# A change to a kernel

A Trainium2 kernel in raw Bass. Each change is traced through the code before it is run; then its result is given, and at the end why.

## The inputs

From the reference program:

~~~python
D_MODEL = 1024
BATCH = 1
SEQ = 256
DEPTH = 2
GRID_W = 64
CTX_LEN = 256
N_MIXERS = 4
EPS = 1e-6
ROPE_THETA = 10000.0
Q_BLOCK = 128
FNET_GROUPS = 8
FNET_GROUP_DIM = D_MODEL // FNET_GROUPS
DIFF_HEAD_DIM = 64
DIFF_HEADS = D_MODEL // (2 * DIFF_HEAD_DIM)
HGRN_EXPAND = 128
HGRN_HEADS = D_MODEL // HGRN_EXPAND
HGRN_HEAD_V = D_MODEL // HGRN_HEADS
HGRN_FORGET_DIM = HGRN_HEADS * HGRN_EXPAND
HGRN_CHUNK = 64
GQA_HEAD_DIM = 128
GQA_Q_HEADS = D_MODEL // GQA_HEAD_DIM
GQA_KV_HEADS = 2
GQA_GROUP = GQA_Q_HEADS // GQA_KV_HEADS
D_FF = -(-8 * D_MODEL // (3 * 256)) * 256
N_FNET_LAYERS = len(range(0, DEPTH, N_MIXERS))
N_DIFF_LAYERS = len(range(1, DEPTH, N_MIXERS))
N_HGRN_LAYERS = len(range(2, DEPTH, N_MIXERS))
N_GQA_LAYERS = len(range(3, DEPTH, N_MIXERS))
DEPTH_2 = 1
D_MIX = D_MODEL
D_LRU = D_MIX // 2
LRU_HEADS = 8
LRU_HEAD_DIM = D_LRU // LRU_HEADS
CONV_WIDTH = 4
LRU_C = 8.0
D_GLA = D_MIX - D_LRU
GLA_HEADS = 4
GLA_DV = D_GLA // GLA_HEADS
TOP_K = 2
def setup_inputs(seed=0):
    out = dict(first_inputs(seed))
    for name, value in second_inputs(seed + 1).items():
        if name != "x":
            out[name + "_2"] = value
    return out
def setup_inputs(seed=0):
    import zlib
    import numpy as np
    out = dict(_drawn_inputs(seed))
    spreads = {}
    factors = {'diff_q_gain': 3.458,
     'diff_k_gain': 4.78,
     'lru_br_2': 18.485,
     'lru_bi_2': 3.961,
     'gla_ba_2': 8.0,
     'b_coarse_2': 8.0,
     'b_fine_2': 8.0,
     'diff_subln_gain': 2.671}
    for name, (base, spread) in spreads.items():
        noise = np.random.default_rng([zlib.crc32(name.encode()), seed]).standard_normal(out[name].shape)
        drawn = base * np.exp(spread * noise) if base else spread * noise
        out[name] = __import__('jax').numpy.asarray(drawn.astype(out[name].dtype))
    for name, factor in factors.items():
        out[name] = (out[name] * factor).astype(out[name].dtype)
    return out
~~~

## The kernel

This version passes the check below. Parts that the changes do not touch are left out, as marked.

~~~python
import math
from contextlib import ExitStack
import numpy as np
import concourse.bass as bass
from concourse import mybir
F32 = mybir.dt.float32
F32R = mybir.dt.float32r
I32 = mybir.dt.int32
U32 = mybir.dt.uint32
ALU = mybir.AluOpType
ACT = mybir.ActivationFunctionType
AX = mybir.AxisListType.X
P = 128
D = 1024
KC = 8
L = 256
L2 = 512
DFF = 2816
FC = DFF // P
# ... lines 20 to 25 stand in the diff
RING2 = 18
SMALL_SLOT, TMP_SLOT = 17, 16
# ... lines 28 to 53 left out
NSM = 0
# ... lines 55 to 58 left out
DIN = (0, 4, 1, 5, 2, 6, 3, 7, 8, 9, 10, 11)
WIN = (0, 1, 4, 5, 6, 7, 2, 3, 8, 9)
SPLIT = [("fnet", b) for b in range(4)]
for _l in range(2):
    SPLIT += [("fin", _l, b) for b in range(22)] + [("fout", _l, half, kb) for half in range(2) for kb in range(6)]
    if _l == 0:
# ... lines 65 to 77 stand in the diff
for _m, _t in enumerate(SPLIT):
    STREAM.append(_t)
    if 1 <= _m - _first <= 24:
# ... lines 81 to 92 stand in the diff
        MOE += [(name, 2 * _p + i, kh) for name in ("eg", "eu") for kh in range(2) for i in range(2)]
    if _p >= 1:
        MOE += [("ed", 2 * _p - 2 + i, half) for half in range(2) for i in range(2)]
EARLY = {("win", WIN[5]): 0, ("win", WIN[6]): 1}
STREAM = [x for t in STREAM for x in [t] + ([MOE[EARLY[t]]] if t in EARLY else [])] + MOE[len(EARLY):]
# ... lines 98 to 105 stand in the diff
    what, b, _ = UNITS[u]
    return ("din", b if what == "q" else 4 + b)
class Signal:
    def __init__(self, sem, events):
        self.sem, self.value, self.count, self.total = sem, {}, 0, len(events)
# ... lines 111 to 113 left out
    def at(self, *name):
        return self.sem, self.value[name]
    def up(self, *name):
        self.count += 1
        assert self.value[name] == self.count, name
        return self.sem, 1
# ... lines 120 to 123 left out
        self.sem, self.count = sem, 0
    def up(self):
        self.count += 1
        return self.sem, 1
    def now(self):
        return self.sem, self.count
def program(nc, wblk, cols_d, cons_d, small_d, wa2_d, xin_d, xnat_d, dft_d, rope_d, out_d):
    ctx = ExitStack()
    with ctx:
# ... lines 133 to 136 left out
        def signal(name, events):
            return Signal(sem(name), events)
# ... lines 139 to 144 left out
        rst = sb("rst", [P, 2, L2])
# ... lines 146 to 148 left out
        pick = sb("pick", [P, 2, 32])
        tiny = sb("tiny", [P, 256])
# ... lines 151 to 153 left out
        def own(name, shape, dt=F32):
            g = nc.sbuf_tensor(name, shape, dt)
            stage.append(g)
            return g.__enter__()
# ... lines 158 to 171 left out
        FN = (L2, L)
        FH, FHID, FHSP, FSIL = [], [], [], []
        NSP = (2, 4)
        stage_sum = []
        def ffn_memory(layer):
            n = FN[layer]
            FH.append((own(f"Hh{layer}", [P, KC, n], F32R), own(f"Hl{layer}", [P, KC, n], F32R)))
            FHID.append(own(f"hid{layer}", [P, FC, L2]))
            FHSP.append(own(f"hsp{layer}", [P, NSP[layer], 2, n], F32R))
# ... lines 181 to 186 stand in the diff
        A4 = own("heads4", [P, 4, 2, L], F32R)
# ... lines 188 to 212 left out
        bank = [twin[i // 2][:, (i % 2) * 512:(i % 2 + 1) * 512] for i in range(8)]
# ... lines 214 to 221 left out
        cact = part(small, NSM, 2, KC, 32)
# ... lines 223 to 242 left out
        eps = lcol[:, 60:61]
        ident, ones = con("ident"), con("ones")
        LAT, CX = (0, L), (L, L2)
        NORM_N = (L2, L2, L2, L, L, L, L)
        NORM_SQ = (None, chunks(FHID[0]), part(att, 0, KC, L2), part(att, 2048, KC, L), narrow(FHID[1]), sq5, xg[:, 0, :, :])
        NORM_STREAMS = ((LAT, CX), (LAT, CX), (LAT, CX), (LAT,), (LAT,), (LAT,), (LAT,))
# ... lines 249 to 256 left out
        NORM_DST = (None, FH[0], AH, FH[1], XH, hM, hM)
        SUM_BANK = (None, 5, 3, 5, 3, 5, 4)
# ... lines 259 to 267 left out
        FILL = [14, 15, SMALL_SLOT, 7, 8, 9, 10, 11, 12, 13, 6, TMP_SLOT] + [(NPRE + i) % RING for i in range(RING)] + [4, 5]
        slots, landings, uses, earlier = {}, {}, {}, {}
        for n, tag in enumerate(STREAM):
            slot = FILL[MOE.index(tag) % RING2] if tag in MOE else sum(t not in MOE for t in STREAM[:n]) % RING
            slots[n], earlier[n], uses[slot] = slot, uses.get(slot, (None, 0))[0], (tag, uses.get(slot, (None, 0))[1] + 1)
            landings[n] = uses[slot][1]
        def landed(tag):
            n = PLACE[tag]
            return s_ring[slots[n]], 16 * landings[n]
        def block_of(tag):
            slot = slots[PLACE[tag]]
            if slot == SMALL_SLOT:
# ... lines 280 to 287 stand in the diff
            return block_of(SPLIT[m])[:, r], whi[:, m % 2, r], wlo[:, m % 2, r]
        events = []
        for m, t in enumerate(SPLIT):
            if t[0] in ("fnet", "fin"):
                mine = [[t + (0,)], [t + (1,)]]
            elif t[0] == "fout":
                kn = 4 if t[3] < 5 else 2
                mine = [[t[:3] + (4 * t[3] + kk,)] for kk in range(kn)]
                if t[1:] == (1, 1, 5):
                    mine = [[]]
                if t[3] == 5:
                    mine[-1:] = [[("fend",) + t[1:3] + (q,)] for q in range(4)]
            elif t[0] == "din" and t[1] < 4:
                mine = [[t + (0,)]]
            elif t[0] == "din":
                mine = [[t + (0,)], [t + (1,)]]
            elif t == ("wout", 3):
                mine = [[t + (0,)], [t]]
            else:
                mine = [[t]]
            mine[-1].append(("done", m))
            events += mine
        s_wmm = signal("weight_products", events)
        s_cond = signal("conditions_ready", [("c0",), ("c2",)])
# ... lines 312 to 322 stand in the diff
        def modulated(layer, s, chunk6):
# ... lines 324 to 329 left out
        s_root = signal("roots", [(r,) for r in range(1, 7)])
        triples = [(r, c, s) for r in (1, 2, 3, 4, 6) for c in range(KC) for s in range(len(NORM_STREAMS[r]))]
        s_ny = signal("normed", triples)
        s_nh = signal("normed_high", [t for t in triples if t[0] < 6])
        s_nl = signal("normed_low", [t for t in triples if 1 <= t[0] < 5])
# ... lines 335 to 435 left out
        d_sil = signal("d_gates", [(x, f) for x in range(NE) for f in range(4)])
# ... lines 437 to 442 stand in the diff
        zflat = Z.rearrange("p c s n -> p (c s n)")
# ... lines 444 to 537 left out
        def expert_block(tag):
            return block_of(tag).rearrange("p (k c) -> p k c", k=4)
# ... lines 540 to 553 stand in the diff
            def room(n):
                slot = slots[n]
                if slot == SMALL_SLOT:
                    e.wait_ge(*s_xp.at("wi", 1))
# ... lines 558 to 563 stand in the diff
                    e.wait_ge(*s_xv.end())
# ... lines 565 to 604 left out
        def pe(e):
            def warm(n, b):
                constants_only(e, n, b)
            def ada_rows(n, ks):
                layer, s = SETS[n]
                for k in ks:
                    tag = ("ada", layer, s, k)
                    w = block_of(tag)
                    e.wait_ge(*landed(tag))
                    if k == 0 and n:
                        e.wait_ge(*s_arow.at(n - 1))
                        if n == 1:
# ... lines 617 to 623 stand in the diff
                e.wait_ge(*s_arow.at(n - 1))
# ... lines 625 to 630 stand in the diff
                if n:
# ... lines 632 to 659 left out
            def turn_tokens(q):
                for t2 in range(2):
                    b = bank[TURN_BANK[t2, q]]
                    for k in range(4):
# ... lines 664 to 674 stand in the diff
            def mm3(out, w, x, start, stop, swap=False):
                for n, (i, j) in enumerate(((0, 0), (0, 1), (1, 0))):
# ... lines 677 to 720 left out
            for c in range(KC):
# ... lines 722 to 734 left out
                if c in MODS:
                    ada_rows(*MODS[c])
                if c == 1:
# ... lines 738 to 744 stand in the diff
                last = len(NORM_STREAMS[2 * layer + 1]) - 1
# ... lines 746 to 748 left out
                first = [parts(("fin", layer, 0), KC), None]
                for what, k in FIRST_PAIRS:
                    if first[what] is None:
# ... lines 752 to 757 stand in the diff
                        t = mm3(bank[2 * what + m][:, 0:n], [w[:, k, m * P:(m + 1) * P] for w in first[what]], [x[:, k, 0:n] for x in H],
                                k == 0, k == KC - 1)
                        if k == KC - 1:
                            t.then_inc(*s_wmm.up("fin", layer, what, m))
# ... lines 762 to 764 left out
                for bp in range(1, 11):
                    for what in range(2):
                        ws = parts(("fin", layer, 2 * bp + what), KC)
# ... lines 768 to 922 left out
            def first_units():
                ws = {}
                for u, k in FIRST_UNITS:
# ... lines 926 to 930 left out
                    if u == 0:
                        e.wait_ge(*s_nl.at(2, k, 1))
                    for m in range(2):
                        t4 = 2 * pr + m
                        for n, (i, j) in enumerate(((0, 0), (0, 1), (1, 0))):
                            t = e.matmul(bank[u][:, m * 256:(m + 1) * 256], AH[i][:, k, t4 * P:(t4 + 1) * P], ws[tag][j][:, k, :],
                                         start=k == 0 and m == 0 and n == 0, stop=k == KC - 1 and n == 2, skip_group_check=True)
# ... lines 938 to 950 stand in the diff
                if u == 10:
# ... lines 952 to 983 left out
                attention_out(c, range(4, KC))
# ... lines 985 to 995 stand in the diff
            def project(n, ms=range(2)):
                b = WIN[n]
                i = bank[n % 3]
                ws = parts(("win", b), KC)
                if n >= 3:
                    e.wait_ge(*s_xa.at("in", WIN[n - 3]))
# ... lines 1002 to 1079 left out
            def mixer_out(b, ks):
# ... lines 1081 to 1098 left out
                    if b == 3 and m == 0:
                        t.then_inc(*s_wmm.up("wout", 3, 0))
# ... lines 1101 to 1108 stand in the diff
                if k % 2 == 0:
                    low_quarter(("win", 0), k // 2)
                e.wait_ge(*s_nl.at(4, k, 0))
# ... lines 1112 to 1118 left out
            t.then_inc(*s_wmm.up("win", 0))
# ... lines 1120 to 1122 left out
                t = e.matmul(bank[3][:, m * L:(m + 1) * L], wa2[:, m * P:(m + 1) * P], glr[0:16, :], start=True, stop=True)
            t.then_inc(*s_xp.up("z"))
# ... lines 1125 to 1131 stand in the diff
            keys_turn()
# ... lines 1133 to 1332 left out
            def up(p):
                for i in range(2):
                    x = 2 * p + i
                    e.wait_ge(*d_selv.at(x))
                    e.wait_ge(*d_cta.at("comb"))
                    if p:
                        e.wait_ge(*d_hid.at(2 * p - 2, 3))
                    e.matmul(bank[4 + i][:, 0:L], selb[0:NE, :], combT[0:NE, :], start=True, stop=True).then_inc(*d_selp.up(x))
                all_tokens(p, "eg")
                all_tokens(p, "eu")
# ... lines 1343 to 1364 left out
        own_a = Chain(sem("act_own"))
        def act(e):
            at = [0]
            def split(upto):
                while at[0] < min(upto, 4 * len(SPLIT)):
                    m, h = divmod(at[0], 4)
                    at[0] += 1
                    w, hi, _ = quarter(m, h)
                    if h == 0:
                        e.wait_ge(*landed(SPLIT[m]))
                        if m >= 2:
                            e.wait_ge(*s_wmm.at("done", m - 2))
                    e.activation(hi, w, ACT.Copy).then_inc(*s_hi.up(m, h))
# ... lines 1378 to 1388 left out
                    square(r, c, ready)
# ... lines 1390 to 1396 stand in the diff
                for c in range(KC):
                    for s, (a, b) in enumerate(NORM_STREAMS[r]):
# ... lines 1399 to 1401 left out
                        e.activation(dst[:, c, a:b], NORM_SQ[r][:, c, a:b], ACT.Identity, bias=modcol(layer, s, chunk6, c)).then_inc(*s_nh.up(r, c, s))
# ... lines 1403 to 1405 left out
            e.wait_ge(*s_zero.at("cact"))
# ... lines 1407 to 1455 left out
            def ffn(layer, ready, after_norm, after_fin, after_block):
                n = FN[layer]
                nsp = NSP[layer]
                hid, hsp, sil = FHID[layer], FHSP[layer], FSIL[layer]
                def high_pair(half, k):
                    e.wait_ge(*s_hid.at(layer, k))
                    before = k - nsp if k >= nsp else FC - 1 - (FC - 1 - k) % nsp
                    if k >= nsp:
                        e.wait_ge(*s_wmm.at("fout", layer, half, before))
                    elif half and before < FC - 1:
                        e.wait_ge(*s_wmm.at("fout", layer, 0, before))
                    elif half:
                        e.wait_ge(*s_wmm.at("fend", layer, 0, 3))
# ... lines 1469 to 1476 stand in the diff
                    for what in range(2):
                        split(4 * (BLK["fin", layer, 2 * bp + what] + 2))
                        for m in range(2):
                            if what == 0:
                                e.wait_ge(*s_wmm.at("fin", layer, 2 * bp, m))
                                if bp:
                                    e.wait_ge(*s_hid.at(layer, 2 * bp - 2 + m))
                                e.activation(sil[:, m, 0:n], bank[(4 * bp + m) % 6][:, 0:n], ACT.Silu).then_inc(*s_sil.up(layer, bp, m))
                        if (bp, what) == (10, 0):
                            for k in range(nsp):
                                high_pair(0, k)
                        after_fin(2 * bp + what)
                for half in range(2):
                    pairs_done = 0 if half else nsp
                    for kb in range(6):
                        kn = 4 if kb < 5 else 2
                        m = BLK["fout", layer, half, kb]
                        for kk in range(kn):
                            while pairs_done < min(FC, 4 * kb + kk + nsp):
                                high_pair(half, pairs_done)
                                pairs_done += 1
                            split(4 * (m + 1) + (kk + 1) * (4 // kn))
                        after_block(6 * half + kb)
# ... lines 1500 to 1507 left out
            ffn(0, None, lambda: None,
# ... lines 1509 to 1517 stand in the diff
                dst = (qT if what == "q" else kT)[:, 2 * b:2 * b + 2, pr * L:(pr + 1) * L]
                e.wait_ge(*s_ut.at(u))
                e.activation(dst, unit_turned(u)[:, :].rearrange("p (h n) -> p h n", h=2), ACT.Copy).then_inc(*s_uk.up(u))
            for u in range(12):
# ... lines 1522 to 1525 left out
                e.wait_ge(*s_wmm.at(*unit_block(u), UNITS[u][2]))
# ... lines 1527 to 1599 left out
            def project(n):
# ... lines 1601 to 1618 left out
                else:
# ... lines 1620 to 1625 stand in the diff
            e.wait_ge(*s_xv.at("lam"))
            e.activation(se, se, ACT.Exp).then_inc(*own_a.up())
            e.wait_ge(*own_a.now())
            e.activation(o_, se, ACT.Ln, bias=1.0).then_inc(*s_xa.up("lam"))
# ... lines 1630 to 1736 left out
        def act_routed(e, last_squares):
            for p in range(NP + 1):
                q = p // 2
                if p < NP:
# ... lines 1741 to 1745 left out
                    if p >= 2:
# ... lines 1747 to 1753 stand in the diff
                        if p == NP and half:
# ... lines 1755 to 1758 left out
                        e.activation(osp[:, 0, half * 512:(half + 1) * 512], bank[6 + half][:, :], ACT.Copy,
                                     scale=gslot[:, (p - 1) % 2:(p - 1) % 2 + 1]).then_inc(*r_oh.up(p - 1, half))
# ... lines 1761 to 1782 left out
        def pool(e):
            e.memset(cact[:, :, :, :], 0.0).then_inc(*s_zero.up("cact"))
            e.memset(eps, EPS).then_inc(*s_zero.up("eps"))
            e.memset(pick[:, 0, 0:1], 1.0)
            e.memset(pick[:, 0, 1:32], 0.0)
# ... lines 1788 to 1807 stand in the diff
            e.wait_ge(*s_tab.at("scaled"))
            for i, name in enumerate(("qgain", "kgain")):
                for table, source, o in ((rotA, "cosr", 0), (rotB, "sinr", 128)):
                    gain = rop(name)[:, o:o + 128].rearrange("p (c d) -> p c d", c=2)
                    for m in range(2):
                        turn = rop(source)[:, 64 * m:64 * m + 64].rearrange("p (o d) -> p o d", o=1).to_broadcast([P, 2, 64])
                        for hh in range(2):
# ... lines 1815 to 1828 stand in the diff
                if pr == 0:
                    if u == 0:
                        e.wait_ge(*s_tab.at("made"))
                    e.tensor_tensor(z, y, rotA[:, 0 if what == "q" else 1, :], ALU.mult).then_inc(*s_ucos.up(u))
                    e.wait_ge(*s_ucos.at(u))
                    e.wait_ge(*s_usin.at(u))
                    e.tensor_tensor(z, z, usin[:, u % 2, :], ALU.add).then_inc(*s_uz.up(u))
# ... lines 1836 to 1868 stand in the diff
            def split(upto):
# ... lines 1870 to 1879 stand in the diff
                pv = turned_rows(n)[:, 0:32].rearrange("p (j g s) -> p s g j", j=4, g=4)
                for s in range(1 if layer == 2 else 2):
                    o = s * 48 + half * 16
                    e.tensor_tensor(mod[:, layer, o:o + 16].rearrange("p (g j) -> p g j", g=4), pv[:, s, :, :],
                                    col(f"ada{layer}", half * 16, 16).rearrange("p (g j) -> p g j", g=4), ALU.add).then_inc(*s_mod.up(n, s))
            def weigh(p, s):
# ... lines 1886 to 1888 left out
                if s == 0:
                    e.wait_ge(*landed(tag))
                    if k:
                        e.wait_ge(*s_adv.at(n, k - 1))
                    elif n > 3:
                        e.wait_ge(*s_adam.at("sum", n - 1))
                if k == 0:
                    t = e.tensor_scalar(ada_sums[s], w, c, None, ALU.mult)
                else:
# ... lines 1898 to 1903 stand in the diff
                t = e.tensor_tensor(NORM_SQ[r][:, c, 0:n], xT[:, c, 0:n], xT[:, c, 0:n], ALU.mult)
                t.then_inc(*(s_sqv.up(r, c) if c < KC - 1 else s_sql.up(r)))
            def merge(r, cs):
                n, sq = NORM_N[r], NORM_SQ[r]
                for c in cs:
# ... lines 1909 to 1911 left out
                    else:
                        e.wait_ge(*own_v.now())
# ... lines 1914 to 1917 left out
            def gains(r):
                layer, chunk6 = NORM_MOD[r]
                name, o = NORM_GAIN[r]
                for s in range(len(NORM_STREAMS[r])):
                    e.wait_ge(*modulated(layer, s, chunk6 + 1))
                    m = mod[:, layer, s * 48 + chunk6 * 8 + 8:s * 48 + chunk6 * 8 + 16]
                    t = e.scalar_tensor_tensor(NORM_A[r, s], m, 1.0, col(name, o, 8), ALU.add, ALU.mult)
                    if r:
# ... lines 1926 to 1936 stand in the diff
                    hi, lo = NORM_DST[r]
                    for s, (a, b) in enumerate(NORM_STREAMS[r]):
                        e.wait_ge(*s_nh.at(r, c, s))
                        e.scalar_tensor_tensor(lo[:, c, a:b], NORM_SQ[r][:, c, a:b], modcol(layer, s, chunk6, c), hi[:, c, a:b].bitcast(F32),
                                               ALU.add, ALU.subtract).then_inc(*s_nl.up(r, c, s))
                for c in range(KC):
# ... lines 1943 to 1950 stand in the diff
            e.wait_ge(s_dft, 16)
            e.wait_ge(*s_xroot.at(0))
            e.reciprocal(xrec, xsq).then_inc(*own_v.up())
            e.wait_ge(*own_v.now())
# ... lines 1955 to 2011 left out
            def ffn(layer, ready, after_fin, after_k, after_add):
# ... lines 2013 to 2016 left out
                def low_pair(half, k):
                    e.wait_ge(*s_hph.at(layer, half, k))
                    e.tensor_tensor(hsp[:, k % nsp, 1, 0:n], hid[:, k, 0:n], hsp[:, k % nsp, 0, 0:n].bitcast(F32),
# ... lines 2020 to 2026 stand in the diff
                        if (bp, what) == (10, 1):
                            for k in range(nsp):
                                low_pair(0, k)
                        for m in range(2):
                            if what == 1:
                                e.wait_ge(*s_wmm.at("fin", layer, 2 * bp + 1, m))
# ... lines 2033 to 2036 left out
                for half in range(2):
                    pairs_done = 2 if half else nsp
                    for kb in range(6):
# ... lines 2040 to 2047 left out
                        if kb == 5:
                            for q in range(4):
# ... lines 2050 to 2053 left out
                                for s in range(ns):
                                    r = slice(s * L, (s + 1) * L)
                                    e.scalar_tensor_tensor(xT[:, c, r], bank[c % 6][:, r], modcol(layer, s, 5, c), xT[:, c, r],
                                                           ALU.mult, ALU.add).then_inc(*s_fx.up(layer, c, s))
# ... lines 2058 to 2068 stand in the diff
                    square(2, 2 * j - 15, lambda c: e.wait_ge(*s_fx.at(0, c, 1)))
                if j == 10 and kk in (1, 2):
# ... lines 2071 to 2073 left out
            def added0(c):
                if c == 7:
# ... lines 2076 to 2082 stand in the diff
            e.tensor_tensor(tiny[:, 64:128], lr[:, 2, :], lr[:, 3, :], ALU.mult).then_inc(*own_v.up())
            e.wait_ge(*own_v.now())
            e.tensor_reduce(lcol[:, 0:2], tiny[:, 0:128].rearrange("p (a b) -> p a b", a=2), AX, ALU.add).then_inc(*s_lam.up("sum"))
            e.tensor_scalar(sgc, col("sg"), 1.0 - LAM_INIT, None, ALU.mult).then_inc(*s_lam.up("sg"))
            def norm_unit(u):
                what, b, pr = UNITS[u]
                ss, rs = usum[:, 8 * (u % 2):8 * (u % 2) + 8], urec[:, 8 * (u % 2):8 * (u % 2) + 8]
# ... lines 2090 to 2197 left out
            def early4(j, kk):
# ... lines 2199 to 2204 left out
            def added1(c):
                if c in (5, 6):
# ... lines 2207 to 2213 stand in the diff
                    split(4 * (BLK["win", b] + 2))
            def conv(i):
                e.wait_ge(*s_xa.at("in", i))
                e.wait_ge(*s_zero.at("lx"))
                for c in (2 * i, 2 * i + 1):
                    for k in range(3):
                        if k:
                            e.wait_ge(*own_v.now())
# ... lines 2222 to 2393 left out
            def own(t):
                t.then_inc(*own_v.up())
                e.wait_ge(*own_v.now())
# ... lines 2397 to 2446 left out
            def added_last(c):
                e.scalar_tensor_tensor(xT[:, c, 0:L], acc(c), modcol(2, 0, 5, c), xT[:, c, 0:L], ALU.mult, ALU.add).then_inc(*s_fin.up(c))
            with e.If(over == 0):
                dve_routed(e, added_last)
                normed(6)
# ... lines 2452 to 2458 stand in the diff
                    added_last(c)
                normed(6)
# ... lines 2461 to 2578 left out
    put("slot", np.tile(np.arange(64) + 1, (P, 1)))
# ... lines 2580 to 2681 left out
~~~

## The check

Each version is built for the chip and then run in the instruction-level simulator with its race detector on. The run must end, and the outputs must be finite and agree with the reference within bounds. A version can fail by a data race, a semaphore race, a deadlock, NaN or inf, wrong values, a read of memory that it has not written, or a refusal by the build. The simulator fills memory that was never written with NaN and refuses most reads of bytes that still belong to an earlier tile. The race detector takes semaphore waits and drains, with what follows from them, as order. Queue order serves between TensorE's matmuls and transposes, except in the row-tile case below; on another engine it does not order a compute instruction's write after an earlier compute instruction's read, whatever the distance. It also counts as data races, when nothing orders them, two engines on one PSUM bank and 32-partition quadrant, reads included; two matmuls from different row tiles of one tiling mode into one bank and quadrant; and two Pool instructions in which different Q7 cores both read or both write the same 16 partitions, the cores being counted from each operand's start partition. A wait on an engine's compute instruction covers its earlier compute instructions. Most reads of SBUF or PSUM bytes last written under another tensor's name are refused, padding included.

## Change 1, to the kernel above

~~~diff
--- before.py
+++ after.py
@@ -20,6 +20,7 @@
 NE = 32
 NP = NE // 2
 EPS = 1e-6
+LN_EXP = "natural_log_exp_and_others"
 LAM_INIT = 0.8 - 0.6 * math.exp(-0.3 * 1)
 BW = 2048
 RING = 4
@@ -65,13 +66,13 @@
         SPLIT += [("din", b) for b in DIN] + [("dout", b) for b in range(4)]
 SPLIT += [("win", b) for b in WIN] + [("wout", b) for b in range(4)]
 BLK = {t: m for m, t in enumerate(SPLIT)}
-POOL_ALL = [BLK["fin", 0, 1], BLK["din", DIN[1]], BLK["fin", 1, 1]]
-def pool_quarters(m):
-    return (0, 1, 2, 3) if m in POOL_ALL else ()
-def dve_quarters(m):
-    return () if m in POOL_ALL else (0, 1, 2, 3)
 def width(tag):
     return BW // 2 if tag[0] == "fout" and tag[3] == 5 else BW
+WEIGHED = {(0, 2 + i): (("fin", 0, 3 * i + 3), 3 * i + 2) for i in range(6)}
+WEIGHED.update({(1, 1 + i): (("fin", 0, 2 * i + 19), 2 * i + 18) for i in range(2)})
+WEIGHED.update({(1, 3 + i): (("fout", 0, j // 6, j % 6), (j, kk)) for i, (j, kk) in enumerate(((3, 1), (4, 1), (6, 1), (7, 1), (8, 1)))})
+WEIGHED.update({(2, 1 + i): (("fin", 1, 2 * i + 4), 2 * i + 4) for i in range(7)})
+PE_ROWS = {n: range(8) if n < 3 else range(2) if n == 6 else range(1) for n in (0, 1, 2, 6, 7, 8)}
 STREAM = [("ada", 0, 0, k) for k in range(6)]
 FRONT = {0: [(0, 6), (0, 7)] + [(1, k) for k in range(5)], 1: [(1, k) for k in range(5, 8)], 2: [(2, k) for k in range(5)], 3: [(2, k) for k in range(5, 8)]}
 _first = BLK["fin", 0, 0]
@@ -81,12 +82,10 @@
         STREAM.append(("ada", 1) + divmod(_m - _first - 1, 8))
     if _t[0] == "fnet":
         STREAM += [("ada", 0, s, k) for s, k in FRONT.get(_t[1], ())]
-    for _after, _s, _ks in ((("din", DIN[1]), 0, range(3)), (("din", DIN[2]), 0, (3,)), (("din", DIN[3]), 0, (4,)), (("din", DIN[4]), 0, (5,)),
-                            (("din", DIN[5]), 0, (6,)), (("din", DIN[6]), 0, (7,)), (("fin", 1, 1), 1, range(3)), (("fin", 1, 2), 1, (3,)), (("fin", 1, 3), 1, (4,)),
-                            (("fin", 1, 4), 1, (5,)), (("fin", 1, 5), 1, (6,)), (("fin", 1, 6), 1, (7,)), (("win", WIN[0]), 2, range(4)),
-                            (("win", WIN[1]), 2, (4,)), (("win", WIN[2]), 2, (5,)), (("win", WIN[3]), 2, (6,)), (("win", WIN[4]), 2, (7,))):
+    for _after, _s, _ks in ((("din", DIN[1]), 0, range(2)), (("fin", 1, 1), 1, range(1)), (("win", WIN[0]), 2, range(1))):
         if _t == _after:
             STREAM += [("ada", 2, _s, k) for k in _ks]
+    STREAM += [("ada", 2, _s, k) for (_s, k), where in WEIGHED.items() if _t == where[0]]
 MOE = []
 for _p in range(NP + 1):
     if _p < NP:
@@ -98,8 +97,8 @@
 PLACE = {t: n for n, t in enumerate(STREAM)}
 NBLK = len(STREAM)
 LAST = MOE[-4:]
-FIRST_PAIRS = [(0, 0), (0, 1), (0, 2), (1, 0), (0, 3), (0, 4), (1, 1), (0, 5), (0, 6), (1, 2), (0, 7)] + [(1, k) for k in range(3, KC)]
-FIRST_UNITS = [x for k in range(KC) for x in [(0, k)] + [(1, k // 2), (2, k // 2)] * (k % 2 and k < 7)] + [(u, k) for k in range(3, KC) for u in (1, 2)]
+FIRST_PAIRS = [(0, 0), (1, 0), (0, 1), (1, 1), (0, 2), (0, 3), (1, 2), (0, 4), (0, 5), (0, 6), (0, 7)] + [(1, k) for k in range(3, KC)]
+FIRST_UNITS = [(u, k) for k in range(4) for u in range(3)] + [(0, 4), (0, 5), (1, 4), (2, 4), (0, 6), (1, 5), (0, 7), (2, 5)] + [(u, k) for k in (6, 7) for u in (1, 2)]
 UNITS = [x for b in range(4) for x in (("q", b, 0), ("k", b, 0), ("k", b, 1))]
 TURNED = [u for u, x in enumerate(UNITS) if x[2] == 0]
 def unit_block(u):
@@ -181,6 +180,8 @@
             FSIL.append(own(f"sil{layer}", [P, 2, n]))
             if layer == 0:
                 stage_sum.append(own("stream_sum", [P, BW]))
+                stage_sum.append(own("last_sum6", [P, BW]))
+                stage_sum.append(own("last_sum7", [P, BW]))
             give_back(2)
         ffn_memory(0)
         AH = (own("Hh", [P, KC, L2], F32R), own("Hl", [P, KC, L2], F32R))
@@ -280,8 +281,7 @@
                 return small[:, NSM - 1024:NSM + 1024]
             return ring[:, slot, :] if slot < RING else flat(tmp) if slot == TMP_SLOT else ring2[:, slot - RING, :]
         s_hi = signal("weights_high", [(m, h) for m in range(len(SPLIT)) for h in range(4)])
-        s_lov = signal("weights_low_dve", [(m, h) for m in range(len(SPLIT)) for h in dve_quarters(m)])
-        s_log = signal("weights_low_pool", [(m, h) for m in range(len(SPLIT)) for h in pool_quarters(m)])
+        s_lov = signal("weights_low", [(m, h) for m in range(len(SPLIT)) for h in range(4)])
         def quarter(m, h):
             n = width(SPLIT[m]) // 4
             r = slice(h * n, (h + 1) * n)
@@ -312,11 +312,12 @@
         s_zero = signal("cleared", [("cact",), ("eps",), ("pick",), ("lx",), ("sT",)])
         events = []
         for n, (layer, s) in enumerate(SETS):
-            mine = [[("sum", n)]] if layer == 1 else [[(n, k)] for k in range(8)]
+            mine = [[(n, k)] for k in PE_ROWS.get(n, ())] + [[("sum", n)]] * (layer > 0)
             mine[-1].append(("rows", n))
             events += mine
         s_adam = signal("ada_products", events)
         s_adv = signal("ada_weighted", [(n, k) for n in (3, 4, 5) for k in range(8)])
+        s_adw = signal("ada_last_weighted", [(6 + s, k) for s, k in WEIGHED])
         s_arow = signal("ada_rows", [(n,) for n in range(9)])
         s_adat = signal("ada_columns", [(n,) for n in range(9)])
         s_mod = signal("modulation", [(n, s) for n in range(9) for s in range(1 if n >= 6 else 2)])
@@ -437,6 +438,7 @@
         d_hid = signal("d_hidden", [(x, f) for x in range(NE) for f in range(4)])
         d_hw = signal("d_hidden_weighted", [(x, f) for x in range(NE) for f in range(4)])
         ada_sums = [tmp.rearrange("p a n -> p (a n)"), stage_sum[0][:, :]]
+        last_sums = {6: stage_sum[1][:, :], 7: stage_sum[2][:, :], 8: ada_sums[0]}
         cd, sd = dft[:, 0:P], dft[:, P:2 * P]
         fbase = dft[:, 256:768].rearrange("p (t n) -> p t n", t=2)
         xsq, xrec = tiny[:, 0:4], tiny[:, 4:8]
@@ -540,14 +542,11 @@
         def acc(c):
             return bank[c // 2][:, (c % 2) * L:(c % 2 + 1) * L]
         def low_parts(e, m):
-            if dve_quarters(m):
-                e.wait_ge(*s_lov.at(m, dve_quarters(m)[-1]))
-            else:
-                e.wait_ge(*s_log.at(m, pool_quarters(m)[-1]))
+            e.wait_ge(*s_lov.at(m, 3))
         def sync(e):
             def used(tag):
                 if tag[0] == "ada":
-                    signal = s_adv if tag[1] == 1 else s_adam
+                    signal = s_adv if tag[1] == 1 else s_adw if tag[1] == 2 and tag[2:] in WEIGHED else s_adam
                     e.wait_ge(*signal.at(3 * tag[1] + tag[2], tag[3]))
                 else:
                     low_parts(e, BLK[tag])
@@ -558,6 +557,8 @@
                     e.wait_ge(*s_adat.at(8))
                 elif slot < RING:
                     used(earlier[n])
+                elif slot in (14, 15):
+                    e.wait_ge(*s_adam.at("rows", slot - 8))
                 elif slot == 7:
                     e.wait_ge(*s_xp.end())
                     e.wait_ge(*s_xa.end())
@@ -617,7 +618,7 @@
                             e.wait_ge(*s_mod.at(0, 1))
                     for g in range(4):
                         t = e.matmul(bank[7][32 * g:32 * g + 32, :], cact[:, 1 if layer == 2 else 0, k, :], w[:, g * 512:(g + 1) * 512],
-                                     start=k == 0, stop=k == 7)
+                                     start=k == 0, stop=k == 7, skip_group_check=layer == 2)
                     t.then_inc(*s_adam.up(n, k))
             def ada_sum(n):
                 e.wait_ge(*s_adv.at(n, 7))
@@ -625,6 +626,12 @@
                 for s in range(2):
                     for g in range(4):
                         t = e.matmul(bank[7][32 * g:32 * g + 32, :], pick[:, s, :], ada_sums[s][:, g * 512:(g + 1) * 512], start=s == 0, stop=s == 1)
+                t.then_inc(*s_adam.up("sum", n))
+            def last_sum(n):
+                e.wait_ge(*s_adw.at(n, 7))
+                for g in range(4):
+                    t = e.matmul(bank[7][32 * g:32 * g + 32, :], pick[:, 0, :], last_sums[n][:, g * 512:(g + 1) * 512],
+                                 start=False, stop=True, skip_group_check=True)
                 t.then_inc(*s_adam.up("sum", n))
             def ada_cols(n):
                 e.wait_ge(*s_arow.at(n))
@@ -664,11 +671,7 @@
                         t = e.transpose(b[:, k * P:(k + 1) * P], zM[:, 4 * q + k, t2 * P:(t2 + 1) * P], ident)
                     t.then_inc(*s_htr.up(t2, q))
             def low_quarter(tag, h):
-                m = BLK[tag]
-                if h in dve_quarters(m):
-                    e.wait_ge(*s_lov.at(m, h))
-                else:
-                    e.wait_ge(*s_log.at(m, h))
+                e.wait_ge(*s_lov.at(BLK[tag], h))
             def parts(tag, k):
                 m = BLK[tag]
                 return [w[:, m % 2, 0:width(tag)].rearrange("p (k c) -> p k c", k=k) for w in (whi, wlo)]
@@ -738,7 +741,16 @@
                     ada_cols(1)
             ada_cols(2)
             sums(1)
-            warm(6, 7)
+            warm(3, 7)
+            def first_products(layer, ws, x):
+                n, r, last = FN[layer], 2 * layer + 1, len(NORM_STREAMS[2 * layer + 1]) - 1
+                e.wait_ge(*s_nh.at(r, 0, last))
+                for m in range(2):
+                    for i in range(2):
+                        e.matmul(bank[m][:, 0:n], ws[i][:, 0, m * P:(m + 1) * P], x[0][:, 0, 0:n], start=i == 0, stop=False)
+                e.wait_ge(*s_nl.at(r, 0, last))
+                for m in range(2):
+                    e.matmul(bank[m][:, 0:n], ws[0][:, 0, m * P:(m + 1) * P], x[1][:, 0, 0:n], start=False, stop=False)
             def ffn(layer, around, after_chunk, after_block):
                 n = FN[layer]
                 H, hsp = FH[layer], FHSP[layer]
@@ -752,6 +764,9 @@
                         first[what] = parts(("fin", layer, what), KC)
                     if k % 2 == 0:
                         low_quarter(("fin", layer, what), k // 2)
+                    if (what, k) == (0, 0):
+                        first_products(layer, first[0], H)
+                        continue
                     if what == 0:
                         e.wait_ge(*s_nl.at(2 * layer + 1, k, last))
                     for m in range(2):
@@ -938,13 +953,11 @@
                     if k == KC - 1:
                         t.then_inc(*s_wmm.up(*tag, pr))
             sums(2)
-            ada_rows(6, range(3))
-            warm(5, 6)
+            ada_rows(6, range(2))
+            last_sum(6)
             first_units()
-            UNIT_ROWS = {3: (3,), 5: (4,), 6: (5,), 8: (6,), 9: (7,)}
             for u in range(3, 12):
                 unit(u)
-                ada_rows(6, UNIT_ROWS.get(u, ()))
                 if u == 3:
                     turn_unit(0)
                 turn_unit(u - 2)
@@ -985,11 +998,9 @@
             for c in range(4, KC):
                 attention_out(c, range(KC))
             def around():
-                ada_rows(7, range(3))
-                warm(3, 6)
+                ada_rows(7, range(1))
+                last_sum(7)
             def after_chunk(p, m):
-                if m and 2 <= p < 7:
-                    ada_rows(7, (p + 1,))
                 if m and p == 9:
                     ada_cols(7)
             ffn(1, around, after_chunk, lambda j: None)
@@ -1101,8 +1112,8 @@
                 if ks[-1] == KC - 1:
                     t.then_inc(*s_wmm.up("wout", b))
             sums(4)
-            ada_rows(8, range(4))
-            warm(2, 2)
+            ada_rows(8, range(1))
+            last_sum(8)
             e.wait_ge(*s_xv.at("wll"))
             ws = parts(("win", 0), KC)
             for k in range(KC):
@@ -1125,7 +1136,6 @@
             warm(2, 4)
             for n in range(1, 5):
                 project(n)
-                ada_rows(8, (n + 3,))
             lru_gates()
             project(5)
             ada_cols(8)
@@ -1390,7 +1400,9 @@
             def root(r):
                 n = NORM_N[r]
                 e.wait_ge(*s_sum.at(r))
-                e.activation(rst[:, 0, 0:n], bank[SUM_BANK[r]][:, 0:n], ACT.Sqrt, bias=eps, scale=1.0 / D).then_inc(*s_root.up(r))
+                e.activation(rst[:, 0, 0:n], bank[SUM_BANK[r]][:, 0:n], ACT.Ln, bias=eps, scale=1.0 / D).then_inc(*own_a.up())
+                e.wait_ge(*own_a.now())
+                e.activation(rst[:, 0, 0:n], rst[:, 0, 0:n], ACT.Exp, scale=-0.5).then_inc(*s_root.up(r))
             def high(r):
                 layer, chunk6 = NORM_MOD[r]
                 dst = NORM_DST[r] if r == 5 else NORM_DST[r][0]
@@ -1469,8 +1481,9 @@
                     e.activation(hsp[:, k % nsp, 0, 0:n], hid[:, k, 0:n], ACT.Copy).then_inc(*s_hph.up(layer, half, k))
                 if layer:
                     squares(3, ready, (6,))
+                e.preload_act_table_set(LN_EXP)
+                split(4 * BLK["fin", layer, 1] + (2 if layer else 4))
                 root(2 * layer + 1)
-                split(4 * (BLK["fin", layer, 1] + 1))
                 high(2 * layer + 1)
                 after_norm()
                 for bp in range(11):
@@ -1509,9 +1522,10 @@
                 lambda p: arow_of(2 + p // 8) if p in (8, 16) else None, early2)
             split(4 * (BLK["din", DIN[0]] + 1))
             e.wait_ge(*s_hpl.at(0, 1, 7))
+            e.preload_act_table_set(LN_EXP)
             squares(2, lambda c: e.wait_ge(*s_fx.at(0, c, 1)), (4, 5, 6))
+            split(4 * (BLK["din", DIN[1]] + 1))
             root(2)
-            split(4 * (BLK["din", DIN[1]] + 1))
             high(2)
             def keep_unit(u):
                 what, b, pr = UNITS[u]
@@ -1620,6 +1634,7 @@
                     t = e.activation(gg[:, 2 * b - 16:2 * b - 14, :], ps, ACT.Silu)
                 t.then_inc(*s_xa.up("in", b))
             e.activation(wls[:, 0, :], sml("wlr"), ACT.Copy).then_inc(*s_xa.up("wlh"))
+            e.preload_act_table_set(LN_EXP)
             squares(4, lambda c: e.wait_ge(*s_fx.at(1, c, 0)), (4, 5, 6))
             root(4)
             high(4)
@@ -1747,7 +1762,7 @@
                         e.wait_ge(*s_rel.at("ed", 2 * p - 3, 1))
                     e.activation(hidT[:, p % 2, :, :], bank[4][:, :].rearrange("p (k n) -> p k n", k=4), ACT.Copy).then_inc(*r_hidT.up(p))
                     if p == NP - 1:
-                        e.activation(tiny[:, 204:205], eps, ACT.Sqrt)
+                        e.preload_act_table_set(LN_EXP)
                 if 1 <= p <= NP:
                     e.wait_ge(*r_gs.at(p - 1))
                     for half in range(2):
@@ -1788,20 +1803,9 @@
             e.memset(pick[:, 1, 0:1], 0.0)
             e.memset(pick[:, 1, 1:2], 1.0)
             e.memset(pick[:, 1, 2:32], 0.0).then_inc(*s_zero.up("pick"))
-            at = [0]
-            def split(upto):
-                while at[0] < min(upto, len(SPLIT)):
-                    m = at[0]
-                    at[0] += 1
-                    for h in pool_quarters(m):
-                        w, hi, lo = quarter(m, h)
-                        e.wait_ge(*s_hi.at(m, h))
-                        e.tensor_tensor(lo, w, hi.bitcast(F32), ALU.subtract).then_inc(*s_log.up(m, h))
-            split(1)
             for c in range(KC):
                 e.wait_ge(*s_d2h.at(c))
                 e.tensor_tensor(yl[:, c, :], fsum[:, c % 2, :, :].rearrange("p s n -> p (s n)"), yh[:, c, :].bitcast(F32), ALU.subtract).then_inc(*s_d2l.up(c))
-            split(BLK["fout", 0, 0, 4] + 1)
             e.wait_ge(*s_adam.at("sum", 5))
             e.wait_ge(s_rope_in, 16)
             e.tensor_scalar(rop("qgain"), rop("qgain"), 0.125, None, ALU.mult).then_inc(*s_tab.up("scaled"))
@@ -1815,14 +1819,9 @@
                             r = (2 * m + hh) * 128
                             t = e.tensor_tensor(table[:, i, r:r + 128].rearrange("p (c d) -> p c d", c=2), turn, gain, ALU.mult)
             t.then_inc(*s_tab.up("made"))
-            split(BLK["din", DIN[2]] + 1)
             for u in range(12):
                 what, b, pr = UNITS[u]
-                if pr == 0:
-                    split(BLK[unit_block(u)] + 2)
                 y, z = uy[:, u % 2, :], uz[:, u % 2, :]
-                if u == 2:
-                    split(BLK["din", DIN[3]] + 1)
                 e.wait_ge(*s_uy.at(u))
                 if u >= 2:
                     e.wait_ge(*s_ut.at(u - 2))
@@ -1836,33 +1835,25 @@
                 else:
                     gain = rop("kgain")[:, 0:128].rearrange("p (o n) -> p o n", o=1).to_broadcast([P, 4, 128])
                     e.tensor_tensor(z.rearrange("p (a n) -> p a n", a=4), y.rearrange("p (a n) -> p a n", a=4), gain, ALU.mult).then_inc(*s_uz.up(u))
-            for b in range(4):
-                split(BLK["din", 8 + b] + 2)
-            split(BLK["win", 0] + 1)
             e.wait_ge(*s_ny.at(4, KC - 1, 0))
             e.wait_ge(*s_nh.at(4, KC - 1, 0))
             e.wait_ge(*s_nl.at(4, KC - 1, 0))
             e.memset(lx[:, :, 0:3], 0.0).then_inc(*s_zero.up("lx"))
             e.memset(rst[:, :, :], 0.0).then_inc(*s_zero.up("sT"))
-            split(BLK["win", 7] + 1)
             e.wait_ge(*s_xa.at("e3"))
             e.tensor_tensor(ke, flat(gk), ge, ALU.mult).then_inc(*s_xg.up("ke"))
-            split(BLK["win", 2] + 1)
             e.wait_ge(*s_xa.at("wi", 1))
             e.wait_ge(*s_xv.at("cv", 3))
             e.tensor_tensor(fli, fli, fxc, ALU.mult).then_inc(*s_xg.up("gx"))
-            split(BLK["win", 8] + 1)
             for c in range(4):
                 e.wait_ge(*s_xv.at("scan", c))
                 e.wait_ge(*s_xa.at("in", 2 + c // 2))
                 e.tensor_tensor(mix[:, c, :], la[:, c, :], ly_[:, c, :], ALU.mult).then_inc(*s_xg.up("y", c))
-            split(BLK["win", 9] + 1)
             for m in range(2):
                 v2 = mix[:, 4 + 2 * m:6 + 2 * m, :]
                 e.wait_ge(*s_xa.at("oh", 2 * m + 1))
                 e.wait_ge(*s_xv.at("kd"))
                 e.tensor_tensor(msq[:, 1 + m, :].rearrange("p (a b) -> p a b", a=2), v2, v2, ALU.mult).then_inc(*s_xg.up("osq", m))
-            split(len(SPLIT))
         own_v = Chain(sem("dve_own"))
         def dve(e):
             at = [0]
@@ -1870,10 +1861,9 @@
                 while at[0] < min(upto, 4 * len(SPLIT)):
                     m, h = divmod(at[0], 4)
                     at[0] += 1
-                    if h in dve_quarters(m):
-                        w, hi, lo = quarter(m, h)
-                        e.wait_ge(*s_hi.at(m, h))
-                        e.tensor_tensor(lo, w, hi.bitcast(F32), ALU.subtract).then_inc(*s_lov.up(m, h))
+                    w, hi, lo = quarter(m, h)
+                    e.wait_ge(*s_hi.at(m, h))
+                    e.tensor_tensor(lo, w, hi.bitcast(F32), ALU.subtract).then_inc(*s_lov.up(m, h))
             def mods(n):
                 layer, half = SETS[n]
                 e.wait_ge(*s_adat.at(n))
@@ -1898,6 +1888,20 @@
                     t = e.scalar_tensor_tensor(ada_sums[s], w, c, ada_sums[s], ALU.mult, ALU.add)
                 if s:
                     t.then_inc(*s_adv.up(n, k))
+            def weigh_last(s, k):
+                tag, n = ("ada", 2, s, k), 6 + s
+                w, c, total = block_of(tag), cact[:, 1, k, 0:1], last_sums[6 + s]
+                e.wait_ge(*landed(tag))
+                if k == PE_ROWS[n][-1] + 1:
+                    t = e.tensor_scalar(total, w, c, None, ALU.mult)
+                else:
+                    e.wait_ge(*s_adw.at(n, k - 1))
+                    t = e.scalar_tensor_tensor(total, w, c, total, ALU.mult, ALU.add)
+                t.then_inc(*s_adw.up(n, k))
+            def weigh_at(when, ss):
+                for (s, k), where in WEIGHED.items():
+                    if s in ss and where[1] == when:
+                        weigh_last(s, k)
             def square(r, c, ready):
                 n = NORM_N[r]
                 ready(c)
@@ -1926,11 +1930,10 @@
                         t.then_inc(*own_v.up())
                 if r == 0:
                     t.then_inc(*s_a0.up(0))
-            def normed(r):
+            def normed(r, after_six=lambda: None):
                 n = NORM_N[r]
+                e.wait_ge(*own_v.now())
                 e.wait_ge(*s_root.at(r))
-                e.reciprocal(rst[:, 0, 0:n], rst[:, 0, 0:n]).then_inc(*own_v.up())
-                e.wait_ge(*own_v.now())
                 pair = 1 <= r < 5
                 def low(c):
                     layer, chunk6 = NORM_MOD[r]
@@ -1943,8 +1946,10 @@
                     for s, (a, b) in enumerate(NORM_STREAMS[r]):
                         y = (hM if r == 6 else NORM_SQ[r])[:, c, a:b]
                         e.scalar_tensor_tensor(y, xT[:, c, a:b], NORM_A[r, s][:, c:c + 1], rst[:, 0, a:b], ALU.mult, ALU.mult).then_inc(*s_ny.up(r, c, s))
-                    if pair and c:
-                        low(c - 1)
+                    if pair and c != 1:
+                        low(max(c - 1, 0))
+                    if pair and c == 5:
+                        after_six()
                 if pair:
                     low(KC - 1)
             e.wait_ge(s_cols, 16)
@@ -2020,7 +2025,9 @@
                                     ALU.subtract).then_inc(*s_hpl.up(layer, half, k))
                 if layer == 0:
                     gains(1)
-                normed(2 * layer + 1)
+                second = 4 * BLK["fin", layer, 1]
+                split(second + 2)
+                normed(2 * layer + 1, lambda: split(second + (2 if layer else 3)))
                 for bp in range(11):
                     for what in range(2):
                         split(4 * (BLK["fin", layer, 2 * bp + what] + 2))
@@ -2058,11 +2065,14 @@
                                 after_add(c)
             def ada_fin(p, m):
                 weigh(p, m)
+                if m:
+                    weigh_at(p, (0, 1))
                 if m and p in (10, 18):
                     mods(2 + p // 8)
             def ada_fout(j, kk):
                 if j < 2 and kk % 2:
                     weigh(22 + j, kk // 2)
+                weigh_at((j, kk), (1,))
                 if (j, kk) == (5, 0):
                     mods(5)
                 if j in (8, 9) and kk == 3:
@@ -2076,7 +2086,9 @@
                     square(2, 7, lambda c: e.wait_ge(*s_fx.at(0, c, 1)))
             e.wait_ge(*s_zero.at("cact"))
             ffn(0, None, ada_fin, ada_fout, added0)
-            normed(2)
+            second = 4 * BLK["din", DIN[1]]
+            split(second + 2)
+            normed(2, lambda: split(second + 3))
             lr = rop("lamrow").rearrange("p (a b) -> p a b", a=4)
             e.wait_ge(s_rope_in, 16)
             e.tensor_tensor(tiny[:, 0:64], lr[:, 0, :], lr[:, 1, :], ALU.mult).then_inc(*own_v.up())
@@ -2207,7 +2219,12 @@
                     merge(4, (c - 1,))
                 if c == 7:
                     square(4, 7, lambda c: e.wait_ge(*s_fx.at(1, c, 0)))
-            ffn(1, None, lambda p, m: mods(7) if (p, m) == (10, 1) else None, early4, added1)
+            def ada_fin1(p, m):
+                if m:
+                    weigh_at(p, (2,))
+                if (p, m) == (10, 1):
+                    mods(7)
+            ffn(1, None, ada_fin1, early4, added1)
             def project(n):
                 b = WIN[n]
                 if n < 9:
@@ -2452,7 +2469,6 @@
             with e.Else():
                 s_fin.count -= KC
                 s_ny.count -= KC
-                own_v.count -= 1
                 dve_dense(e)
                 e.wait_ge(*s_rel.end())
                 for c in range(KC):
~~~

### Trace

Step 1, inventory in diff order.
- `LN_EXP` is a string. `POOL_ALL`, `pool_quarters` and `dve_quarters` go; `WEIGHED` and `PE_ROWS` arrive.
- `STREAM` places layer-2 "ada" blocks differently. `FIRST_PAIRS` and `FIRST_UNITS` are reordered.
- `last_sum6` and `last_sum7`, 8 KiB each, join layer 0's stage memory. `s_lov` covers all quarters; `s_log` goes.
- `s_adam` events are rebuilt, `s_adw` is new, and `last_sums[8]` is `ada_sums[0]` (tmp).
- sync: `used` and `room` change; slots 14 and 15 wait on "rows" 6 and 7.
- PE: `last_sum` in bank 7, `first_products` in banks 0 and 1, fewer `ada_rows` and `warm` calls.
- ACT: `root` becomes Ln then Exp; table preloads; `split` moves before `root`.
- Pool loses its splits. DVE splits everything, gains `weigh_last`, and `normed` loses its reciprocal. The Else branch drops `own_v.count -= 1`.

Step 2, signal order. `Signal.up` asserts the listed order. For n=6, `s_adam` lists (6,0), (6,1), ("sum",6), with "rows" on the last; PE runs `ada_rows(6, range(2))` then `last_sum(6)`. For 7 and 8 it is one row and then the sum. Sets 3 to 5 keep only the sum.
`s_adw` lists (6,2)..(6,7), (7,1)..(7,7), (8,1)..(8,7). DVE issues (6,k) at p=2,5,8,11,14,17; (7,1) and (7,2) at p=18 and 20; (7,3)..(7,7) at (3,1),(4,1),(6,1),(7,1),(8,1); and (8,k) at p=4..16 of layer 1. The orders agree.

Step 3, can the four-slot ring lock? Around p=2 of layer 0 the stream is fin3, ada1(2), ada2(0,2), fin4, ada1(3). DVE at p=2 splits through fin3, runs `weigh(2, m)`, then `weigh_at(2, (0, 1))`, which is stream order. fin4 needs the block four back, ada1(1), consumed at p=1. Near the outputs the stream is fout3, ada2(1,3), fout4, ada2(1,4), fout5; at j=4 fout5 needs fout3, already used. In layer 1, fin4, ada2(2,1), fin5: at p=4 fin5 is split before the ada block is weighed, but both fit in four slots. The last trip, p=16, has the same shape. `used` picks `s_adw` through `tag[2:] in WEIGHED`, otherwise `s_adam.at(n,k)`, and the remaining keys (6,0), (6,1), (7,0), (8,0) exist. No cycle.

Step 4, arithmetic of the split rows. `weigh_last` starts at `k == PE_ROWS[n][-1] + 1`, that is 2, 1, 1, with `tensor_scalar`, so the buffer is written before it is accumulated. Later trips wait `s_adw.at(n, k - 1)`. PE waits `s_adw.at(n,7)`, and `pick[:, 0, :]` has 1 in column 0 only, so row 0 receives the partition sum. The scalar `cact[:, 1, k, 0:1]` is the column that feeds row 0 in `ada_rows`, and `mods` reads only s=0 for layer 2.
Does `start=False` add? Row k=0 uses `start=True` in each quadrant, and no write to bank 7 except set 6's own row k=1, with `start=False`, lies between it and `last_sum`. The Trainium skill's PSUM page says a write without the first flag adds where the bits are set, and these bits are set.

Step 5, lifetime of the sums. `last_sum6` is read after `sums(2)`, `last_sum7` at the start of layer 1's feed-forward, both after `give_back(2)`. Whether attention tensors cover those bytes lies in omitted lines. What is printed: the expert loads into 14 and 15 now wait for "rows" 6 and 7, closing the overlap the diff itself points at. For tmp, the previous reader printed under the name `ada_sums` is `ada_sum(5)`, and `mods(5)` on DVE follows it before layer 1. Slot 16's load gate is not fully visible. No conflict is shown.

Step 6, does `normed` lose an order? The old reciprocal's completion covered all earlier DVE work. Now `own_v.now()` covers `gains`, whose last instruction increments it. The `xT` writes are covered otherwise: `s_root` follows `s_sum`, which follows squares made from those writes. The y write over `NORM_SQ` follows PE's read by the same chain. `rst` is read after the Exp that raises `s_root`, and Ln to Exp is ordered by `own_a`. In value, exp(-0.5·ln(v)) is the reciprocal root; v is positive through `eps`, and the ScalarE page puts both functions in this set.

Step 7, early splits and `low`. ACT now splits fin1 before `root`. For layer 0 its m-2 is fnet 3; for layer 1 it is dout 3. Both finish before the matching sums, so `root` is not part of their cause. DVE's `split(second + 2)` and the call at c=5 need only quarters ACT has finished by then: four for layer 0 and DIN[1]; two for layer 1, where the second call is empty. `low` runs 0 at c=0, none at c=1, 1 at c=2, 6 at c=7, then 7: complete and ordered.

Step 8, the reordered products. `FIRST_PAIRS` has k=0..7 for both inputs; every (1,k) follows (0,k), which carries the `s_nl` wait. `first_products` starts with hi·hi, then lo·hi after `s_nh`, then hi·lo after `s_nl`: three terms, one start per bank, and quarter 0 is waited for.
`FIRST_UNITS` is also complete; finishes come as (0,7), (1,7), (2,7), matching `s_wmm`. (1,6) needs quarter 3 of DIN[1], which DVE now makes after `normed(2)`. Unit 0 is finished before it, so norm work on unit 0 cannot be the blocker; the DVE call that reaches quarter 3 is in omitted lines. No printed line makes it wait on unit 1.

Step 9, removed Pool work. Every printed user of `s_log` is changed. The remaining Pool operations keep the waits they had, among them `s_d2h`, `s_uy`, `s_ut`, `s_xa`, `s_xv`.

Step 10, the branch. `normed(6)` no longer raises `own_v`, so dropping the Else correction matches. If `root(6)` stood in both ACT arms, `own_a` would run one high in the Else arm; where it stands is omitted, and the first-traced arm would be unaffected. `preload_act_table_set` is not described by the Trainium skill; its argument is a set name found there.

Step 11, weighing. No printed line yields a race, cycle or wrong sum. The riskiest access is PE's late read of `last_sum7`, guarded by `s_adw.at(n, 7)` before it and by slot 15's wait on `s_adam.at("rows", 7)` after it; its memory through attention remains unseen. Second is DIN[1]'s last quarter. The forecast is a pass.

Verdict before the run: it passes the check (chance of passing: 75 in 100).

### Result

The version passed the check. It also gave the right result on a Trainium2 chip.

## Why change 1 passed

A near version deadlocked:

~~~text
DeadlockException: Deadlock detected!
simulate(): machine quiescent with 35 timeline(s) still parked — deadlock:
  core 0 I-10818: parked on SemWait { wait: SyncWait { sync_type: semaphore, id: 153, ant_name: Some("normed_low"), wait_mode: sem_ge_imm, wait_value: Some(38), wait_reg: None }, receive_overhead_ns: 29 }
  core 0 I-1781: parked on SemWait { wait: SyncWait { sync_type: semaphore, id: 151, ant_name: Some("normed"), wait_mode: sem_ge_imm, wait_value: Some(39), wait_reg: None }, receive_overhead_ns: 8 }
[cut]
~~~

From that version to this one:

~~~diff
--- before.py
+++ after.py
@@ -2028,5 +2028,5 @@
                 second = 4 * BLK["fin", layer, 1]
                 split(second + 2)
-                normed(2 * layer + 1, lambda: split(second + 3))
+                normed(2 * layer + 1, lambda: split(second + (2 if layer else 3)))
                 for bp in range(11):
                     for what in range(2):
~~~

The place most easily broken is layer 1's early split of the second input block. ACT makes only two high quarters before the norm, by `split(4 * BLK["fin", layer, 1] + (2 if layer else 4))`, then runs `root(3)` and `high(3)`. `high` needs `s_ny` for every chunk before the next ACT split. DVE's `normed` calls `after_six` at c=5. A low quarter waits on `s_hi` of the same quarter, so that call may ask for no quarter that ACT makes after `high`.

With `split(second + (2 if layer else 3))` the layer 1 call is empty, since `split(second + 2)` ran already. Layer 0 asks for a third quarter, and ACT has made four.

The near version asked for the third in both layers. In layer 1 DVE then stops at c=5, before y of c=6. Roots 1 and 2 give 32 events on each semaphore, so `normed` 39 is (3, 6, 0) and `normed_low` 38 is (3, 5, 0). At c=5 DVE has raised `normed` to 38 and, through `low(4)`, `normed_low` to 37. The parked waits fit: 39 is likely ACT's in `high`, 38 likely PE's first products. DVE's own wait is in the cut part. The rule, that each engine runs its waits in its written order, comes from the code and the message.

The trace in hindsight. The forecast was right. Step 7 decided it: it compared the quarters ACT finishes before `root` with those DVE asks for at c=5, and found "two for layer 1, where the second call is empty". The near run confirms that a third there locks. 

Step 5 rested on left-out lines for the memory of `last_sum6` and `last_sum7`, step 8 for the call that makes the last quarter of `DIN[1]`, and step 10 for where `root(6)` stands; step 10 also left the preload builder open. The pass settles these for the simulator's check on the path that ran, except where `root(6)` stands and with it the Else arm's `own_a` count, which stay open, and the chip run gave the right result.

To carry over. When one engine's conversions are moved ahead of a norm and another engine's matching call is placed inside that norm's loop, compare the counts for each layer: the inner call may ask only for quarters whose producer does not itself wait on later trips of that loop.
